# A change to a kernel

A Trainium2 kernel in raw Bass. Each change is traced through the code before it is run; then its result is given, and at the end why.

## The inputs

From the reference program:

~~~python
D_MODEL = 1024
BATCH = 1
SEQ = 2048
DEPTH = 1
DEC_BATCH = 8
DEC_SEQ = 8
PAST_LEN = 8192
PAGE_SIZE = 128
HEAD_DIM = 64
H_A = 8
Q_LORA = 384
KV_LORA = 256
QK_NOPE = 64
QK_ROPE = 32
V_HEAD = 64
H_B = 4
DILATED_PATTERNS = ((128, 1), (512, 4), (2048, 16))
WIN_MAX = 2048
ROT_DIM = HEAD_DIM // 4
H_C = 4
N_MEM = 256
MIX_A = H_A * V_HEAD
MIX_B = H_B * HEAD_DIM
MIX_C = H_C * HEAD_DIM
MIX_WIDTH = MIX_A + MIX_B + MIX_C
ROPE_THETA = 500000.0
EPS = 1e-6
Q_BLOCK = 128
ATT_SCALE = HEAD_DIM ** -0.5
MLA_SCALE = (QK_NOPE + QK_ROPE) ** -0.5
PROJ_SIZES = (Q_LORA, KV_LORA, QK_ROPE, MIX_B, MIX_B, MIX_B, MIX_C, MIX_WIDTH)
D_PROJ = sum(PROJ_SIZES)
SPLIT_POINTS = tuple(int(c) for c in np.cumsum(PROJ_SIZES)[:-1])
kernel_name = 'hymba_mla_dilated_memxattn_decode_step'
_drawn_inputs = setup_inputs
def setup_inputs(seed: int = 0) -> dict:
    key = jax.random.key(seed)
    ks = jax.random.split(key, 21)
    n_pages = PAST_LEN // PAGE_SIZE
    n_used = DEC_BATCH * n_pages
    n_pool = n_used + n_used // 4
    buf_len = min(WIN_MAX, PAST_LEN)
    def normal(k, shape, scale=1.0):
        return jax.random.normal(k, shape, jnp.float32) * scale
    def gain(k, n):
        return 1.0 + normal(k, (DEPTH, n), 0.01)
    page_table = jax.random.permutation(ks[5], n_pool)[:n_used].reshape(DEC_BATCH, n_pages).astype(jnp.int32)
    return {
        'x_prompt': normal(ks[0], (BATCH, SEQ, D_MODEL)),
        'x_sample': normal(ks[1], (DEC_BATCH, DEC_SEQ, D_MODEL)),
        'mem_prompt': normal(ks[2], (BATCH, N_MEM, D_MODEL)),
        'cache_ckv': normal(ks[3], (DEPTH, n_pool, PAGE_SIZE, KV_LORA)),
        'cache_krope': normal(ks[4], (DEPTH, n_pool, PAGE_SIZE, QK_ROPE)),
        'page_table': page_table,
        'cache_win_k': normal(ks[6], (DEPTH, DEC_BATCH, buf_len, H_B, HEAD_DIM)),
        'cache_win_v': normal(ks[7], (DEPTH, DEC_BATCH, buf_len, H_B, HEAD_DIM)),
        'cache_mem_k': normal(ks[8], (DEPTH, DEC_BATCH, N_MEM, H_C, HEAD_DIM)),
        'cache_mem_v': normal(ks[9], (DEPTH, DEC_BATCH, N_MEM, H_C, HEAD_DIM)),
        'norm_in': gain(ks[10], D_MODEL),
        'w_in': normal(ks[11], (DEPTH, D_MODEL, D_PROJ), D_MODEL ** -0.5),
        'q_a_norm': gain(ks[12], Q_LORA),
        'w_uq': normal(ks[13], (DEPTH, Q_LORA, H_A, QK_NOPE + QK_ROPE), Q_LORA ** -0.5),
        'kv_a_norm': gain(ks[14], KV_LORA),
        'w_uk': normal(ks[15], (DEPTH, KV_LORA, H_A, QK_NOPE), KV_LORA ** -0.5),
        'w_uv': normal(ks[16], (DEPTH, KV_LORA, H_A, V_HEAD), KV_LORA ** -0.5),
        'mem_norm': gain(ks[17], D_MODEL),
        'w_mem_kv': normal(ks[18], (DEPTH, D_MODEL, 2 * MIX_C), D_MODEL ** -0.5),
        'w_out': normal(ks[19], (DEPTH, MIX_WIDTH, D_MODEL), MIX_WIDTH ** -0.5),
        'norm_final': 1.0 + normal(ks[20], (D_MODEL,), 0.01),
    }
def setup_inputs(seed=0):
    import zlib
    import numpy as np
    out = dict(_drawn_inputs(seed))
    spreads = {}
    factors = {'cache_ckv': 7.248,
     'cache_krope': 8.0,
     'norm_in': 5.728,
     'q_a_norm': 8.0,
     'kv_a_norm': 5.792,
     'mem_norm': 5.769,
     'norm_final': 5.872}
    for name, (base, spread) in spreads.items():
        noise = np.random.default_rng([zlib.crc32(name.encode()), seed]).standard_normal(out[name].shape)
        drawn = base * np.exp(spread * noise) if base else spread * noise
        out[name] = jnp.asarray(drawn.astype(out[name].dtype))
    for name, factor in factors.items():
        out[name] = (out[name] * factor).astype(out[name].dtype)
    return out
~~~

## The kernel

This version passes the check below. Parts that the changes do not touch are left out, as marked.

~~~python
from collections import namedtuple
from contextlib import ExitStack
import math
import numpy as np
import concourse.bass as bass
from concourse import mybir
F32 = mybir.dt.float32
F32R = mybir.dt.float32r
I32 = mybir.dt.int32
ALU = mybir.AluOpType
ACT = mybir.ActivationFunctionType
AXX = mybir.AxisListType.X
AXY = mybir.AxisListType.XY
P = 128
D = 1024
DK = D // P
SEQ = 2048
NT_PROMPT = SEQ // P
# ... lines 19 to 22 left out
H_A, NOPE, ROPE, VH = 8, 64, 32, 64
QL, KVL = 384, 256
H_B, H_C, HD = 4, 4, 64
# ... lines 26 to 43 left out
FB_CQ, FB_CKV, FB_QC, FB_QB, FB_KB, FB_KR, FB_N = 0, 3, 5, 7, 9, 11, 12
FEATURES = FB_KR * P + ROPE
FEATURE_STORES = 4
Programs = namedtuple("Programs", "sync gpsimd tensor scalar vector")
Projected = namedtuple("Projected", "x_first mem_stored featT_stored")
WindowHooks = namedtuple("WindowHooks", "wait_stored")
FirstUnit = namedtuple("FirstUnit", "load load_third cast cast_third split split_third")
# ... lines 51 to 79 left out
def input_projection(nc, io, in_rms, mkT, mv, x_raw, ident, zero, owner, kept):
    RAW = 3
    with ExitStack() as stack:
# ... lines 83 to 91 left out
        rows = b.sb("rows", [P, 2, D])
# ... lines 93 to 97 left out
        cq, ckv, qc, kr = (feats[:, :, f * P:f * P + n] for f, n in ((FB_CQ, QL), (FB_CKV, KVL), (FB_QC, 256), (FB_KR, ROPE)))
# ... lines 99 to 141 left out
        def _(sp):
# ... lines 143 to 149 left out
            def load_x(n, u):
                sp.wait_ge(x_low, n + 1)
                sp.dma_start(x_raw[:, u, :, :], io["xT"].rearrange("(k p) t -> p k t", p=P)[:, :, bass.ds(n * P, P)]).then_inc(x_loaded[u], 16)
            def load(n, u):
                sp.wait_ge(rope_done, n + 1)
                sp.dma_start(rot[:, u, :], io["rot"][bass.ds(n * P, P), :]).then_inc(rot_loaded[u], 16)
                sp.wait_ge(rows_used, n + 1)
                sp.dma_start(rows[:, u, :], io["x"][bass.ds(n * P, P), :]).then_inc(rows_loaded[u], 16)
# ... lines 158 to 168 left out
            for k in range(2, DK):
# ... lines 170 to 172 left out
                if k == DK - 1:
                    sp.dma_start(kv_gain[:], io["kv_gain"].rearrange("(o n) -> o n", o=1).broadcast_to([P, KVL])).then_inc(consts, 16)
                    sp.dma_start(q_gain[:], io["q_gain"].rearrange("(o n) -> o n", o=1).broadcast_to([P, QL])).then_inc(consts, 16)
                    sp.dma_start(ident, io["ident"]).then_inc(consts, 16)
# ... lines 177 to 203 left out
        def _(pool):
            def store(n, u, again=True):
# ... lines 206 to 208 left out
                pool.dma_start(io["ckv_out"][t, :], ckv[:, u, :]).then_inc(stored, 16)
# ... lines 210 to 293 left out
        def _(dve):
# ... lines 295 to 305 left out
            def tile(n, k, u, acc_of, ahead=1, between=None):
# ... lines 307 to 324 left out
                dve.tensor_copy(in_rms[:, bass.ds(n, 1)], r[:, u, 0:1]).then_inc(r_done, 1)
                dve.wait_ge(staging_free, n + 1)
                dve.scalar_tensor_tensor(cq[:, u, :], acc_of[0][:, 0:QL], r[:, u, 1:2], q_gain[:], ALU.mult, ALU.mult).then_inc(dve_evac, 1)
                dve.scalar_tensor_tensor(ckv[:, u, :], acc_of[1][:, 0:KVL], r[:, u, 2:3], kv_gain[:], ALU.mult, ALU.mult).then_inc(dve_evac, 1)
# ... lines 329 to 377 left out
        def _(pe):
# ... lines 379 to 436 left out
            pe.wait_ge(rope_done, NT_PROMPT + 3)
            pe.wait_ge(act_evac, NT_PROMPT * NC + 2 * NC)
# ... lines 439 to 446 left out
class Host:
    CH, CW = 512, 256
    RAW = SEQ + 4 * CW
    KR = 8 * PAGE // P * ROPE
    EARLY, ITEMS_EARLY = 3, 2
    def __init__(self, b, zero, ident):
        self.buf, self.zero, self.ident = b.sb("buf", [P, self.RAW]), zero, ident
# ... lines 454 to 456 left out
        self.pages_loaded = [b.sem(f"page_loaded{l}") for l in range(2 * self.ITEMS_EARLY)]
        self.items_kr_loaded = [b.sem(f"item_kr_loaded{n}") for n in range(self.ITEMS_EARLY)]
        self.first_keys = b.sem("first_keys")
# ... lines 460 to 463 left out
class LatentWeights:
    CH = 512
# ... lines 466 to 488 left out
def prompt_windows_and_memory(nc, io, mkT, mv, x_raw, projected, ahead, host, owner):
    REC = 256 + 2 * H_B
    NBUF, NREC, NPROBS, PART = 4, 6, 3, SEQ // 4
# ... lines 492 to 521 left out
    with ExitStack() as stack:
# ... lines 523 to 529 left out
        ident = host.ident
# ... lines 531 to 537 left out
        outT = b.sb("outT", [P, 2, 2, P])
        scores = b.ps("scores", [P, 2, 2, H_B // 2, 2 * P])
        turned = b.ps("turned", [P, 2, H_B, 2, HD])
# ... lines 541 to 544 left out
        turned_done, turned_act, turned_dve, out_done, out_kept_act, out_kept_dve = (
            b.sem(n) for n in ("turned_done", "turned_act", "turned_dve", "out_done", "out_kept_act", "out_kept_dve"))
# ... lines 547 to 615 left out
        def gpsimd(pool):
# ... lines 617 to 657 left out
            EARLY = 6
# ... lines 659 to 670 left out
        def tensor(pe, product):
# ... lines 672 to 697 left out
            def turn(g):
                n, u = blocks_of(g), g % 2
                pe.wait_ge(turned_act, g)
                pe.wait_ge(turned_dve, g)
# ... lines 702 to 708 left out
            def value(g):
# ... lines 710 to 712 left out
                pe.wait_ge(turned_dve, g + 1)
# ... lines 714 to 718 left out
                for k in range(2):
                    for j in range(2 - n, 2):
                        for h in (2 * k, 2 * k + 1):
                            val = mv[:, j, h * HD:(h + 1) * HD] if seg == "mem" else v_tile[:, (g - NT_PROMPT) % NBUF, j, h * HD:(h + 1) * HD]
# ... lines 723 to 748 left out
        def scalar(act):
# ... lines 750 to 756 left out
            def keep_turned(g):
# ... lines 758 to 761 left out
                act.activation(probsT[:, u, :, 2 - n:, 0:HD], turned[:, 0, :, 2 - n:, :], ACT.Copy).then_inc(turned_act, 1)
            def keep_out_rows(g):
                if out_on_act[g]:
                    keep_out(act, g)
                    act.activation(outT[:, g % 2, :, :], outs[:, 0:2, :], ACT.Copy).then_inc(out_kept_act, 1)
# ... lines 767 to 773 left out
        def vector(dve):
# ... lines 775 to 789 left out
            def keep_turned(g):
# ... lines 791 to 794 left out
                dve.tensor_copy(probsT[:, u, :, 2 - n:, HD:], turned[:, 1, :, 2 - n:, :]).then_inc(turned_dve, 1)
            def keep_out_rows(g):
                if not out_on_act[g]:
                    keep_out(dve, g)
                    dve.tensor_copy(outT[:, g % 2, :, :], outs[:, 0:2, :]).then_inc(out_kept_dve, 1)
            def result(g):
                r, u = g % NREC, g % 2
                if SLOTS[g][0] == "mem":
# ... lines 803 to 807 left out
                    dve.tensor_tensor(rec[:, r, 0:256].rearrange("p (h d) -> p h d", d=HD), back[:, 0:256].rearrange("p (h d) -> p h d", d=HD),
                                      total[:, u, :].rearrange("p (h o) -> p h o", o=1).broadcast_to([P, H_B, HD]), ALU.mult).then_inc(result_done, 1)
# ... lines 810 to 823 left out
        return WindowHooks(wait_stored), Programs(sync, gpsimd, tensor, scalar, vector)
class SampleState:
    def __init__(self, b):
        rows = H_A * DEC_T
# ... lines 828 to 833 left out
        self.half_rows_of = b.sb("half_rows_of", [P, 2 * Host.ITEMS_EARLY], I32, padded=False)
# ... lines 835 to 841 left out
class PromptState:
    CH = 512
    def __init__(self, b):
        self.val = b.sb("val", [P, NT_PROMPT, H_A, VH])
# ... lines 846 to 859 left out
def prompt_latent_projections(nc, io, prompt, sample, ahead, host, owner):
    CH = 512
# ... lines 862 to 873 left out
    with ExitStack() as stack:
# ... lines 875 to 880 left out
        val, q_nope, q_rope, k_nope = prompt.val, prompt.q_nope, prompt.q_rope, prompt.k_nope
# ... lines 882 to 897 left out
        ident = host.ident
# ... lines 899 to 913 left out
        kr_loaded, kr_high, kr_low = b.sem("kr_loaded"), prompt.kr_high, prompt.kr_low
# ... lines 915 to 930 left out
        def sync(sp, before, first):
# ... lines 932 to 941 left out
            for c in range(NCK):
# ... lines 943 to 953 left out
                if c == 1:
                    sp.wait_ge(share_link, 6)
                    sp.dma_start(io["shares"].rearrange("(w p) c -> p w c", p=P), ahead.stat[:].rearrange("p w g c -> p w (g c)")).then_inc(ahead.shares_stored, 16)
                    for j in range(PG):
                        lanes = slice(P // PG * j, P // PG * (j + 1))
                        sp.dma_start(pages[lanes, 0:N_PAGES - PG + 1], io["pages"][:, j:N_PAGES - PG + 1 + j].broadcast_to([P // PG, N_PAGES - PG + 1])).then_inc(paged, 16)
# ... lines 960 to 1088 left out
        def scalar(act, first):
# ... lines 1090 to 1113 left out
            for c in range(NCK):
                for i in range(PER):
# ... lines 1116 to 1126 left out
                    if i < OUTS_V:
                        act.activation(val[:, c * 4 + i, :, :].rearrange("p h n -> p (h n)"), src, ACT.Copy).then_inc(act_kept, 1)
# ... lines 1129 to 1143 left out
        def vector(dve, first):
# ... lines 1145 to 1187 left out
            for c in range(NCK):
                if c == NCK - 1:
# ... lines 1190 to 1192 left out
                    link(dve.tensor_scalar(sample.rows_of[:], pages[:].rearrange("p (g j) -> p g j", j=PG)[:, :, 0], float(PAGE // M_ROWS), lane_row[:, 0:1], ALU.mult, ALU.add), laned, 3)
                    halves = sample.half_rows_of[:].rearrange("p (n i) -> p n i", i=2)
                    for i in range(2):
                        dve.tensor_scalar(halves[:, :, i], sample.rows_of[:, 0:host.ITEMS_EARLY], 2.0, float(i), ALU.mult, ALU.add)
                cols = slice(c * CH, (c + 1) * CH)
                for i in range(PER):
# ... lines 1199 to 1210 left out
                    if i < OUTS_V:
                        dve.tensor_copy(val[:, c * 4 + i, :, :].rearrange("p h n -> p (h n)"), src).then_inc(dve_kept, 1)
# ... lines 1213 to 1237 left out
            first.split_third(dve)
            dve.wait_ge(roped, 2 * NCK)
        return product, Programs(sync, gpsimd, tensor, scalar, vector)
def prompt_latent_attention(nc, io, prompt, sample, host, owner):
    QB = 2
    CW = QB * P
    CH = 512
    NI = SEQ // CW
    UNITS = [(m, i) for m in range(H_A // 2) for i in (range(NI) if m % 2 == 0 else reversed(range(NI)))]
    NU = len(UNITS)
    def key_blocks(i, j):
        return QB * i + j + 1
# ... lines 1250 to 1253 left out
    STEPS_OF_SCORES = [(u, j, c) for u, (m, i) in enumerate(UNITS) for j in range(QB) for c in range(chunks(i, j))]
    SCORES = [(u, j, c, s) for u, j, c in STEPS_OF_SCORES for s in range(2)]
    PAIRS = [i + 1 for m, i in UNITS]
# ... lines 1257 to 1259 left out
    unit_end = [first_of.get(u + 1, len(STEPS_OF_SCORES)) for u in range(NU)]
    score_at = {entry: n for n, entry in enumerate(SCORES)}
    rows_of_chunks = [(u, j) for u, (m, i) in enumerate(UNITS) for j in range(QB) if chunks(i, j) > 1]
    row_of_chunks = {row: n for n, row in enumerate(rows_of_chunks)}
    def groups(u):
        return -(-PAIRS[u] // 2)
    GROUPS = [(u, list(range(2 * g, min(2 * g + 2, PAIRS[u])))) for u in range(NU) for g in range(groups(u))]
    slots_of = [sum(2 * groups(v) for v in range(u)) for u in range(NU + 1)]
    SCORED_AHEAD = 2
    def scored_by(t):
        for u in range(NU):
# ... lines 1271 to 1276 left out
    def order():
# ... lines 1278 to 1285 left out
        for n in range(len(GROUPS) + 1):
# ... lines 1287 to 1289 left out
            for what in PLACES[max(len(turns), len(values))][min(end - k, 4)]:
# ... lines 1291 to 1297 left out
                elif what == "v" and values:
                    u, p = values.pop(0)
                    yield ("value", u, p)
                    if p == PAIRS[u] - 1:
# ... lines 1302 to 1307 left out
    pair_at = {(u, p): sum(PAIRS[:u]) + p for u in range(NU) for p in range(PAIRS[u])}
    def turns_until(r):
        return sum(what == "turn" for what, u, p in ring[:r])
    def last_turn(u):
        return ring_at["turn", u, PAIRS[u] - 1]
    with ExitStack() as stack:
# ... lines 1314 to 1316 left out
        probs = b.sb("probs", [P, 2, 2 * QB, SEQ])
        with ExitStack() as until_last_heads:
            even = Buffers(nc, until_last_heads, "mla", owner=owner)
            even_k_hi, even_k_lo = (even.sb(n, [P, SEQ], F32R) for n in ("even_k_hi", "even_k_lo"))
# ... lines 1321 to 1326 stand in the diff
        k_hi, k_lo = (even_k_hi, odd_k_hi), (even_k_lo, odd_k_lo)
        val, kr_parts = prompt.val, prompt.kr_parts
        turned_into = [half[:].rearrange("p (a b) t -> p a b t", a=2)[:, a, :, :] for half in (prompt.k_nope, prompt.q_nope) for a in range(2)]
        RING = len(turned_into)
        outT = b.sb("outT", [P, 2, CW])
        out = b.sb("out", [P, 2, QB, 2, VH])
        mask = b.sb("mask", [P, CH])
        zero = host.zero
        ident = host.ident
        NR = 8 * QB * 2
# ... lines 1337 to 1340 left out
        inv = b.sb("inv", [P, NR])
        scores = b.ps("scores", [P, 3, CH])
        turned = b.ps("turned", [P, 2, 2, CH])
# ... lines 1344 to 1350 left out
        ring_done, turned_act, turned_dve, pv_done, out_kept, inverted = (
            b.sem(n) for n in ("ring_done", "turned_act", "turned_dve", "pv_done", "out_kept", "inverted"))
# ... lines 1353 to 1357 left out
        def load_first(sp):
# ... lines 1359 to 1365 left out
        def load_third(sp):
# ... lines 1367 to 1369 left out
            sp.wait_ge(prompt.k_stored, 48)
# ... lines 1371 to 1382 left out
        def cast_first(act):
            act.wait_ge(host.first_loaded, 48)
            act.wait_ge(prompt.projected, LAT_KEYS)
# ... lines 1386 to 1389 left out
        def cast_third(act):
            cast_first_k(act, 2)
        def split_first(dve):
# ... lines 1393 to 1398 left out
        def split_third(dve):
            split_first_k(dve, 2)
        def sync(sp):
            def load_q(u):
# ... lines 1403 to 1406 left out
                if u == 6:
                    sp.wait_ge(prompt.qn_stored, 16 * SEQ // CH)
                    sp.wait_ge(prompt.qr_last_stored, 64)
# ... lines 1410 to 1417 left out
            def store(u):
                m, i = UNITS[u]
                sp.wait_ge(turned_dve, ring_at["back", u, 0] + 1)
# ... lines 1421 to 1423 left out
            sp.wait_ge(prompt.k_stored, 16 * SEQ // CH)
            sp.dma_start(k_raw[:, 3 * CH:], io["mla_k"][0:P, 3 * CH:]).then_inc(first_k_loaded[3], 16)
            for what, a, p in STEPS:
                if what == "score" and STEPS_OF_SCORES[a][1:] == (0, 0):
                    u = STEPS_OF_SCORES[a][0] + 2
                    if 3 < u < NU:
# ... lines 1430 to 1434 left out
            for s in range(2):
                sp.wait_ge(stored[s], 16 * (NU // 2))
        def gpsimd(pool, given_back):
            pool.wait_ge(host.mask_loaded, 16)
            pool.tensor_copy(mask[:], host.mask_ahead).then_inc(masks, 1)
            def split_q(u):
                v = u % QBUF
                if u == 1:
                    pool.wait_ge(host.second_loaded, 32)
                    pool.wait_ge(prompt.projected, LAT_KEYS)
                else:
                    pool.wait_ge(q_loaded[u % 2], 32 * (u // 2))
                if u == 2:
                    pool.wait_ge(prompt.projected, LAT_ALL)
# ... lines 1449 to 1464 left out
            for u in range(1, NU):
# ... lines 1466 to 1470 left out
                if u % NI in (5, 6) and u // NI + 1 < H_A // 2:
                    for c in (0, 1) if u % NI == 5 else (2, 3):
                        split_k(u // NI + 1, c)
# ... lines 1474 to 1479 stand in the diff
            pool.wait_ge(scores_done, 2 * unit_end[NI * (H_A // 2 - 1) - 1])
            for l in range(1, host.EARLY):
                pool.indirect_dma_start(pages_ahead[:, l - 1, :], None, ckv_rows, rows[l]).then_inc(host.pages_loaded[l], 16)
# ... lines 1483 to 1488 stand in the diff
                m, i = UNITS[u]
                if j == 0 and c == 0:
                    if u == 0:
# ... lines 1492 to 1512 left out
            def slot_free(r):
                if r >= 2:
                    pe.wait_ge(turned_act, turns_until(r - 1))
                    pe.wait_ge(turned_dve, r - 1)
            def turn(u, p):
                i = UNITS[u][1]
                r = ring_at["turn", u, p]
                pe.wait_ge(exp_done, 2 * QB * (u + 1))
                slot_free(r)
                for kb in range(2):
                    at = 2 * p + kb
                    for w in range(2 * QB):
                        s, j = divmod(w, QB)
# ... lines 1526 to 1530 left out
                        for lane in range(2):
                            rows = slice(64 * lane, 64 * lane + 64)
                            mm = pe.transpose(turned[:, r % 2, lane, (kb * 2 * QB + w) * 64:(kb * 2 * QB + w + 1) * 64],
                                              probs[rows, u % 2, w, src * P:(src + 1) * P], ident[rows, rows])
                mm.then_inc(ring_done, 1)
            def value(u, p):
                m, i = UNITS[u]
                g, r = pair_at[u, p], ring_at["turn", u, p]
                pe.wait_ge(turned_act, turns_until(r + 1))
                pe.wait_ge(turned_dve, r + 1)
                if p == 0 and u:
                    pe.wait_ge(out_kept, u)
                for kb in range(2):
                    at = 2 * p + kb
                    q0 = max(0, at - QB * i) * P
                    for s in range(2):
                        mm = pe.matmul(outs[64 * s:64 * s + 64, q0:CW], val[:, at, 2 * m + s, :],
                                       turned_into[g % RING][:, kb, s * CW + q0:(s + 1) * CW], start=at == 0, stop=at == 2 * PAIRS[u] - 1)
                mm.then_inc(pv_done, 1)
            def back(u):
                r = ring_at["back", u, 0]
# ... lines 1552 to 1558 stand in the diff
                    score(a)
                elif what == "turn":
                    turn(a, p)
                elif what == "value":
# ... lines 1563 to 1565 left out
        def kept_lanes(u, p, lane):
            g, r = pair_at[u, p], ring_at["turn", u, p]
            dst = turned_into[g % RING].rearrange("p b (j l) -> p (b j) l", l=P)[:, :, 64 * lane:64 * lane + 64]
            return dst, turned[:, r % 2, lane, :].rearrange("p (m l) -> p m l", l=64)
        def scalar(act):
            def exponentials(u, j, s):
                at, w = ((u * QB + j) * 2 + s) % NR, s * QB + j
# ... lines 1573 to 1578 left out
            def keep_turned(u, p):
                g, r = pair_at[u, p], ring_at["turn", u, p]
                act.wait_ge(ring_done, r + 1)
                if g == 0:
                    act.wait_ge(prompt.k_stored, 16 * SEQ // CH)
                if g == 2:
                    act.wait_ge(prompt.qn_stored, 16 * SEQ // CH)
                if g >= RING:
                    act.wait_ge(pv_done, g - RING + 1)
                dst, src = kept_lanes(u, p, 0)
                act.activation(dst, src, ACT.Copy).then_inc(turned_act, 1)
            def keep_out(u):
                act.wait_ge(pv_done, pair_at[u, PAIRS[u] - 1] + 1)
                if u >= 2:
                    act.wait_ge(ring_done, ring_at["back", u - 2, 0] + 1)
                act.activation(outT[:, u % 2, :], outs[:, 0:CW], ACT.Copy).then_inc(out_kept, 1)
            waiting = []
            for what, a, p in STEPS:
# ... lines 1597 to 1610 left out
                elif what == "value" and p == PAIRS[a] - 1:
                    keep_out(a)
        def vector(dve):
            def keep_scores(n):
                u, j, c, s = SCORES[n]
                i = UNITS[u][1]
                at, w, wide = ((u * QB + j) * 2 + s) % NR, s * QB + j, width(u, j, c)
# ... lines 1618 to 1621 left out
                add = mask[:, CH - wide:] if last else zero.broadcast_to([P, CH])
# ... lines 1623 to 1628 left out
            def keep_turned(u, p):
                g, r = pair_at[u, p], ring_at["turn", u, p]
                dve.wait_ge(ring_done, r + 1)
                if g == 0:
                    dve.wait_ge(prompt.k_stored, 16 * SEQ // CH)
                if g == 2:
                    dve.wait_ge(prompt.qn_stored, 16 * SEQ // CH)
                if g >= RING:
                    dve.wait_ge(pv_done, g - RING + 1)
                dst, src = kept_lanes(u, p, 1)
                dve.tensor_copy(dst, src).then_inc(turned_dve, 1)
            def finish(u):
                r, rows = ring_at["back", u, 0], slice(2 * QB * u % NR, 2 * QB * u % NR + 2 * QB)
                dve.wait_ge(exp_done, 2 * QB * (u + 1))
                dve.reciprocal(inv[:, rows], total[:, rows]).then_inc(inverted, 1)
                dve.wait_ge(inverted, u + 1)
# ... lines 1645 to 1653 stand in the diff
                    dve.wait_ge(ring_done, last_turn(NU - 5) + 1)
                    dve.wait_ge(ring_done, last_turn(NU - 3) + 1)
                if k < 4:
                    src = pages_ahead[:, 0, :] if l else host.page
                    dve.wait_ge(host.pages_loaded[l], 16)
                    dve.transpose(first_keys[:, l, half, KEYS_AT:], src[:, half * KEYS_AT:(half + 1) * KEYS_AT]).then_inc(host.first_keys, 1)
                else:
                    dve.wait_ge(host.items_kr_loaded[0], 16)
                    dve.transpose(first_keys[:, half, 0, KR_AT:KEYS_AT], host.pages_kr[half]).then_inc(host.first_keys, 1)
            dve.wait_ge(masks, 1)
            pieces = 0
            for what, a, p in STEPS:
# ... lines 1666 to 1671 left out
                elif what == "turn":
                    keep_turned(a, p)
                    if a >= NU - 2 and pieces < 6:
                        for k in range(pieces, pieces + 2):
                            turn_first_keys(k)
# ... lines 1677 to 1683 stand in the diff
        self.ckv = b.sb("ckv", [P, self.PAGES, 8, KVL])
        self.items = [self.ckv[:, i:i + 2, :, :].rearrange("p i m c -> p (i m) c") for i in range(0, self.PAGES, 2)]
        self.pairs = [self.ckv[:, i, :, :].rearrange("p (k m) c -> p k (m c)", k=2) for i in range(self.PAGES)]
# ... lines 1687 to 1690 left out
        self.junk, self.y, self.rows = spare[:, D:], self.raw[0], self.pairs[1]
        self.blocks, self.mixed = self.raw[4], self.raw[5].rearrange("p (b c j t) -> p b c j t", b=4, c=2, t=UNIT)
        self.mix = host.buf[:, SEQ:SEQ + D]
        with b.nc.sbuf_tensor("late_turned", [P, 2, 2, D], F32, side=b.side) as turned:
            self.turned = turned[:].rearrange("p i h d -> p i (h d)").rearrange("p i (m c) -> p i m c", c=KVL)
        self.x_hi, self.x_lo = (b.sb(n, [P, DK, P], F32R) for n in ("x_hi", "x_lo"))
        self.wg_hi, self.wg_lo = (b.sb(n, [P, D], F32R) for n in ("wg_hi", "wg_lo"))
        self.sample_mix = self.junk[0:NS, 0:MIX_A]
        self.gate_loaded = [b.sem(f"gate_loaded{i}") for i in range(4)]
# ... lines 1700 to 1706 stand in the diff
    NPAIR, PER_SAMPLE = NP // 2, NG // 2
    Q = H_A * DEC_T
    W = H_B * DEC_T
# ... lines 1710 to 1714 left out
    M = GK // P
    HALF = M // 2
# ... lines 1717 to 1726 left out
    rows_of = sample.rows_of
    ident = host.ident
    ident2 = b.sb("ident2", [P, Q])
    w_v = [sample.q_rot[:], sample.q_lat[:].rearrange("p r s q -> p (r s) q")[:, 0:H_A, :]]
    shared = b.sb("shared", [P, DEC_B, Q])
    latT = b.sb("latT", [P, 2, H_A, NS])
    krT = b.sb("krT", [P, 2, 2, M * ROPE])
    keysT = b.sb("keysT", [P, 2, M, KVL])
    turned = [late.turned, keysT[:]]
# ... lines 1736 to 1743 left out
    pT = b.sb("pT", [P, 2, M, Q])
    probs = b.sb("probs", [P, M, P])
# ... lines 1746 to 1760 left out
    more = b.sb("more", [P, 2, 2 * M, KVL])
    kr = b.sb("kr", [P, ITEMS, 2 * M * ROPE])
# ... lines 1763 to 1767 left out
    q_quad, q_rot, nb, total, acc = sample.q_quad, sample.q_rot, sample.nb, sample.total, sample.acc
# ... lines 1769 to 1778 left out
    q_loaded = sample.q_loaded
    k_turned, scores_done, max_done, biased, exp_done, shrunk, p_done, pT_kept, pv_done, acc_done = (
        b.sem(n) for n in ("k_turned", "scores_done", "max_done", "biased", "exp_done", "shrunk", "p_done", "pT_kept", "pv_done", "acc_done"))
# ... lines 1782 to 1791 left out
    CONSTS, EARLY, ITEMS_EARLY = 4, host.EARLY, host.ITEMS_EARLY
    def page_at(l):
        by_row = lambda page: page.rearrange("p (m c) -> p m c", c=KVL)
        if l == 0:
            return by_row(host.page)
# ... lines 1797 to 1803 stand in the diff
    LAST_EARLY = NP - 2 * ITEMS
    PAST_LINKS, WIN_LINKS = 9, 13
    K_LOADS, V_LOADS = (DEC_T + 2) * 16, (DEC_T + 3) * 16
    rider_before = lambda n: RIDES.get(n - 1)
    def kr_at(l):
        n, i = divmod(l, 2)
        return kr[:, n % ITEMS, i * M * ROPE:(i + 1) * M * ROPE] if n >= ITEMS_EARLY else host.pages_kr[l]
    def sync(sp, output):
# ... lines 1812 to 1818 left out
        def load_window(s):
# ... lines 1820 to 1822 left out
            else:
                sp.wait_ge(pv_done, EARLY)
# ... lines 1825 to 1840 left out
        for h in range(2):
            sp.dma_start(ident2[h * Q:(h + 1) * Q, :], io["ident"][h * Q:(h + 1) * Q, h * Q:(h + 1) * Q]).then_inc(consts, 16)
            sp.dma_start(swap[h * Q:(h + 1) * Q, :], io["ident"][(1 - h) * Q:(2 - h) * Q, :]).then_inc(consts, 16)
        sp.dma_start(late.gain[:], io["in_gain"]).then_inc(late.gate_loaded[0], 16)
        load_window(0)
        for s in range(1, DEC_B):
            load_window(s)
            if s + 1 < DEC_B:
                sp.wait_ge(scores_done, PER_SAMPLE * s)
                sample.load_queries(sp, io, s + 1)
# ... lines 1851 to 1855 left out
        for i in range(4):
            sp.wait_ge(pv_done, LAST_EARLY + i + 1)
# ... lines 1858 to 1872 left out
        eng.wait_ge(win_dve, DEC_B)
        eng.wait_ge(win_valued, 2 * DEC_B)
    def wait_all_used(eng):
# ... lines 1876 to 1887 stand in the diff
            if before >= ITEMS_EARLY:
                pool.wait_ge(k_turned, 6 * before)
            pool.indirect_dma_start(kr[:, u, :], None, kr_rows, rows).then_inc(item_loaded[u], 16)
# ... lines 1891 to 1897 stand in the diff
        pool.memset(ways, 1.0).then_inc(ways_set, 1)
        pool.memset(ways_mask[:], 0.0).then_inc(ways_set, 1)
        pool.wait_ge(k_turned, 6)
# ... lines 1901 to 1914 left out
        pool.tensor_tensor(first, first, late.gain[:, 0:1].broadcast_to([P, D]), ALU.mult).then_inc(late.gained, 1)
# ... lines 1916 to 1927 left out
    def keys_at(n, h):
        if n == 0:
            return first_keys[:, :, h, SEQ // 2:].rearrange("p i (m c) -> p i m c", c=KVL)
        return turned[n % 2][:, :, h * HALF:(h + 1) * HALF, :]
    def rotary_at(n, h):
        if n == 0:
            return first_keys[:, :, 0, SEQ // 2 - host.KR + h * P:SEQ // 2 - host.KR + (h + 1) * P]
# ... lines 1935 to 1940 left out
    def tensor(pe, output):
# ... lines 1942 to 1961 left out
        def wait_for_keys(n, s):
# ... lines 1963 to 1971 left out
            else:
                pe.wait_ge(host.first_keys, 6)
        def turn_probs(n):
# ... lines 1975 to 1979 left out
            for j in range(M):
                for h in range(2):
                    mm = pe.transpose(by_block[:, h, j, :], probs[h * Q:(h + 1) * Q, j, :], ident[h * Q:(h + 1) * Q, h * Q:(h + 1) * Q])
            mm.then_inc(p_done, 1)
        def value(n, lo, hi):
# ... lines 1985 to 1990 left out
            for at in range(lo, hi):
                i, j = divmod(at, HALF)
                for h in range(2):
                    mm = pe.matmul(outs[h * Q:(h + 1) * Q, 0:KVL], pT[:, h, at, :], page_at(2 * n + i)[:, h * HALF + j, :],
                                   start=at == 0, stop=at == M - 1)
                if j == HALF - 1:
                    mm.then_inc(pv_done, 1)
        def turn_rows(s, k):
# ... lines 1999 to 2004 left out
            for c in range(2):
                for m in range(tiles):
                    for r in range(2):
                        lanes = slice(r * Q, (r + 1) * Q)
                        mm = pe.transpose(scores[:, 2 * c + r, m * Q:(m + 1) * Q], k_rows[lanes, first + m, c * P:(c + 1) * P], ident[lanes, lanes])
# ... lines 2010 to 2076 left out
        for n in range(NPAIR):
# ... lines 2078 to 2094 left out
            if s is None and n:
                value(n - 1, 2, M)
# ... lines 2097 to 2104 left out
            if n in RIDES:
                turn_rows(RIDES[n], 0)
                value(n, 0, M)
# ... lines 2108 to 2110 left out
        value(NPAIR - 1, 0, M)
# ... lines 2112 to 2124 left out
        for h in range(H_A):
            for c in range(2):
                mm = pe.matmul(outs[0:NS, h * VH:(h + 1) * VH], latT[:, c, h, :], w_v[c][:, h, :], start=c == 0, stop=c == 1)
# ... lines 2128 to 2132 left out
    def scalar(act, output):
# ... lines 2134 to 2139 left out
        def keep_probs(n):
            act.wait_ge(p_done, n + 1)
            if n:
                act.wait_ge(pv_done, 2 * n)
# ... lines 2144 to 2166 left out
        for n in range(NPAIR):
# ... lines 2168 to 2178 left out
                act.activation(fall[:, :, 0:LAST], fall[:, :, 0:LAST], ACT.Exp, scale=-1.0).then_inc(fin_exp, 1)
            exponentials(n)
            keep_probs(n)
# ... lines 2182 to 2188 stand in the diff
                scale_rows(range(0, 4))
            if n == LEFT + 2:
                scale_rows(range(4, 8))
# ... lines 2192 to 2198 left out
    def vector(dve, output):
# ... lines 2200 to 2202 left out
        def turn_keys(l, k):
            if k == 0:
                if l >= 2 * ITEMS_EARLY:
                    dve.wait_ge(item_loaded[l // 2 % ITEMS], loads_of(l // 2))
                else:
                    dve.wait_ge(host.pages_loaded[l], 16)
# ... lines 2209 to 2211 left out
            if k < 2:
                some = slice(k * HALF, (k + 1) * HALF)
                dve.transpose(turned[l // 2 % 2][:, l % 2, some, :].rearrange("p m c -> p (m c)"), page_at(l)[:, some, :].rearrange("p m c -> p (m c)")).then_inc(k_turned, 1)
            else:
                dve.transpose(krT[:, l // 2 % 2, l % 2, :], kr_at(l)).then_inc(k_turned, 1)
        def maxima(n):
            s, g = divmod(n, PER_SAMPLE)
            u = n % 2
            dve.wait_ge(scores_done, n + 1)
            link(dve.tensor_reduce(gmax[:, u:u + 1], scores[:, :, 0:2 * P], AXY, ALU.max), max_done, n + 1)
            dve.tensor_scalar(nb[:, s, g + 1:g + 2], gmax[:, u:u + 1], -MLA_SCALE, nb[:, s, g:g + 1], ALU.mult, ALU.min).then_inc(biased, 1)
# ... lines 2223 to 2236 left out
        def accumulate(n):
            s = n // PER_SAMPLE
            dve.wait_ge(pv_done, 2 * n + 2)
# ... lines 2240 to 2247 left out
        def window_queries():
            dve.wait_ge(q_zero, 1)
            dve.wait_ge(win_consts, 64)
            for at, src in ((0, qbT), (W, qcT)):
                for c in range(2):
                    dve.tensor_tensor(q_side[:, c, :, at:at + W].rearrange("p s (h t) -> p s h t", t=DEC_T),
                                      src[:, c, :].rearrange("p (s o t) -> p s o t", o=1, t=DEC_T).broadcast_to([P, DEC_B, H_B, DEC_T]),
                                      own_head[:, c * H_B:(c + 1) * H_B].rearrange("p (o h u) -> p o h u", o=1, u=1).broadcast_to([P, DEC_B, H_B, DEC_T]),
# ... lines 2256 to 2281 left out
        def past_shares(some, across, k):
# ... lines 2283 to 2290 left out
            dve.tensor_tensor(shared[:, some, :], ident2[:].rearrange("p (o q) -> p o q", o=1).broadcast_to([P, count, Q]),
                              share[:, some].rearrange("p (s o) -> p s o", o=1).broadcast_to([P, count, Q]), ALU.mult).then_inc(fin_link, 1)
# ... lines 2293 to 2300 left out
        def window_shares():
# ... lines 2302 to 2308 left out
            dve.tensor_tensor(w_win[:], w_win[:], den_win[:].rearrange("q (o s) -> q o s", o=1).broadcast_to([W, 3, DEC_B]), ALU.mult).then_inc(win_link, 1)
# ... lines 2310 to 2314 left out
            link(dve.scalar_tensor_tensor(mine, moved[:, s, 0:KVL], w_win[:, 1, s:s + 1], mine, ALU.mult, ALU.add), win_link, 14 + s)
            dve.scalar_tensor_tensor(mine, acc_win[0:W, 1, s, 0:KVL], w_win[:, 2, s:s + 1], mine, ALU.mult, ALU.add).then_inc(win_dve, 1)
        for n in range(NPAIR):
            s = rider_before(n)
# ... lines 2319 to 2326 stand in the diff
                if s is not None:
                    maxima_of_rows(s, 1)
                turn_keys(2 * n + 3, 0)
                turn_keys(2 * n + 3, 1)
                turn_keys(2 * n + 3, 2)
            else:
                for at in range(0, 4):
                    combine(at)
# ... lines 2335 to 2350 stand in the diff
                past_falls(slice(0, LAST), other, 0)
                window_shares()
            if n == LEFT + 2:
                past_shares(slice(0, LAST), other, 0)
# ... lines 2355 to 2383 left out
    return SampleHooks(keysT[:].rearrange("p u (a m) c -> p (u a) (m c)", a=2), store_heads, wait_rows_used, wait_all_used), Programs(sync, gpsimd, tensor, scalar, vector)
def output_projection(nc, io, in_rms, late, host, samples, stack, owner):
# ... lines 2386 to 2390 left out
    ident = host.ident
    pats = b.sb("pats", [P, 2, 256])
    x_raw, junk, out, rows = late.x, late.junk, late.y, late.rows
# ... lines 2394 to 2448 left out
        rows = io["w_out"].rearrange(split_feature, q=4, f=UNIT)[k]
# ... lines 2450 to 2454 left out
    def sync(sp):
        def load_x(n):
            sp.wait_ge(x_low, n + 1)
            sp.dma_start(x_raw, io["xT"].rearrange("(k p) t -> p k t", p=P)[:, :, bass.ds(n * P, P)]).then_inc(x_loaded, 16)
        def load(n, u, first=False):
            t = bass.ds(n * P, P)
            sp.wait_ge(gated_done, n + 1)
            if isinstance(n, int) and n == NT_PROMPT:
# ... lines 2463 to 2480 left out
        sp.dma_start(f_gain[:], io["final_gain"].rearrange("(o n) -> o n", o=1).broadcast_to([P, D])).then_inc(consts, 16)
# ... lines 2482 to 2500 left out
    def gpsimd(pool):
# ... lines 2502 to 2511 left out
        def store(n):
            pool.wait_ge(normed, n + 3)
            pool.dma_start(io["y_out"][bass.ds(n * P, P), :], out).then_inc(stored, 16)
# ... lines 2515 to 2590 left out
    def vector(dve):
# ... lines 2592 to 2602 left out
        def split_x(n, u):
            dve.wait_ge(x_high, n + 1)
            dve.tensor_tensor(x_lo[:], x_raw, x_hi[:].bitcast(F32), ALU.subtract)
            dve.tensor_copy(rms[:, u:u + 1], in_rms[:, bass.ds(n, 1)]).then_inc(x_low, 1)
# ... lines 2607 to 2729 left out
def program(nc, io):
    with ExitStack() as stack:
# ... lines 2732 to 2736 left out
        with ExitStack() as memory_stack:
# ... lines 2738 to 2743 left out
            ident = top.sb("ident", [P, P])[:]
            projected = input_projection(nc, io, in_rms, mkT, mv, x_raw, ident, kept[:, NT:], projecting, early)
            host = Host(top, kept[:, NT:], ident)
            sample = SampleState(Buffers(nc, sample_stack, "sample", side="right", owner=keep))
            ahead = LatentWeights(Buffers(nc, ahead_stack, "ahead", side="right", owner=early), host)
            stored, windows = prompt_windows_and_memory(nc, io, mkT, mv, x_raw, projected, ahead, host, early)
        with ExitStack() as prompt_stack:
            b = Buffers(nc, prompt_stack, "prompt", owner=keep)
            prompt = PromptState(b)
# ... lines 2753 to 2782 left out
        late = LateWeights(Buffers(nc, stack.enter_context(ExitStack()), "late", owner=keep), host)
        memory = stack.enter_context(ExitStack())
# ... lines 2785 to 2809 left out
def angles(positions, half):
    inv = np.power(np.float32(500000.0), -np.arange(half, dtype=np.float32) / np.float32(half)).astype(np.float32)
    return (positions.astype(np.float32)[:, None] * inv[None, :]).astype(np.float32)
def window_multiplicity():
    rows = [16 * (16 * g + p % 16) + p // 16 for g in range(6) for p in range(P)] + list(range(1536, WIN + DEC_T))
    mult = np.zeros((DEC_T, len(rows)), np.float32)
# ... lines 2816 to 2826 left out
    mult = window_multiplicity()
# ... lines 2828 to 2839 left out
OUTS = {"y_out": (TOK, D), "ckv_out": (TOK, KVL), "kr_out": (TOK, ROPE), "wk_out": (TOK, 256), "wv_out": (TOK, 256),
        "mk_out": (NMEM, 256), "mv_out": (NMEM, 256)}
def kernel(x_prompt, x_sample, mem_prompt, cache_ckv, cache_krope, page_table, cache_win_k, cache_win_v,
# ... lines 2843 to 2855 left out
    data = {
        "x": x, "xT": x.T, "mem": f(mem_prompt)[0], "memT": f(mem_prompt)[0].T,
        "w_in": w[:, order], "w_gate": w[:, 1696:], "w_mem": f(w_mem_kv)[0], "w_out": f(w_out)[0],
        "in_gain": column(norm_in[0]), "mem_gain": column(mem_norm[0]),
        "q_gain": f(q_a_norm)[0], "kv_gain": f(kv_a_norm)[0], "final_gain": f(norm_final),
        "w_uq": uq, "w_uk": f(w_uk)[0].transpose(1, 0, 2), "w_uv": f(w_uv)[0].transpose(1, 0, 2),
# ... lines 2862 to 2869 left out
    arrays, io = {}, {}
# ... lines 2871 to 2873 left out
        io[name] = nc.dram_tensor(f"in_{name}", a.shape, mybir.dt.from_np(a.dtype), kind="ExternalInput").ap()
    for name, shape in OUTS.items():
        io[name] = nc.dram_tensor(name, shape, F32, kind="ExternalOutput").ap()
    for name, shape in SCRATCH.items():
        io[name] = nc.dram_tensor(name, shape, F32).ap()
    program(nc, io)
    res = run_bass_kernel_spmd(nc, [arrays], core_ids=[0]).results[0]
    y, ckv, kr, wk, wv, mk, mvo = (np.asarray(res[n]) for n in OUTS)
# ... lines 2882 to 2888 left out
~~~

## The check

Each version is built for the chip and then run in the instruction-level simulator with its race detector on. The run must end, and the outputs must be finite and agree with the reference within bounds. A version can fail by a data race, a semaphore race, a deadlock, NaN or inf, wrong values, a read of memory that it has not written, or a refusal by the build. The simulator fills memory that was never written with NaN and refuses most reads of bytes that still belong to an earlier tile.

## Change 1, to the kernel above

~~~diff
--- before.py
+++ after.py
@@ -1321,6 +1321,8 @@
         pages_ahead = b.sb("pages_ahead", [P, Host.EARLY - 1, SEQ])
         first_keys = probs[:, 1, :, :].rearrange("p (i h) t -> p i h t", i=2)
         KEYS_AT, KR_AT = SEQ // 2, SEQ // 2 - host.KR
+        FAR = NT_PROMPT // 2
+        page_far = prompt.val[:, FAR:FAR + 4, :, :].rearrange("p b h d -> p (b h d)")
         q_parts = b.sb("q_parts", [P, QBUF, 4, CW], F32R)
         odd_k_hi, odd_k_lo = (b.sb(n, [P, SEQ], F32R) for n in ("odd_k_hi", "odd_k_lo"))
         qn_hi, qn_lo, qr_hi, qr_lo = (q_parts[:, :, n, :] for n in range(4))
@@ -1474,6 +1476,7 @@
             ckv_rows = io["cache_ckv"].rearrange("n (r m) c -> (n r) (m c)", m=8 * PAGE // P)
             kr_rows = io["cache_kr"].rearrange("n (r m) d -> (n r) (m d)", m=16 * PAGE // P)
             rows = [bass.IndirectOffsetOnAxis(ap=sample.half_rows_of[:, l:l + 1], axis=0) for l in range(host.EARLY)]
+            last_rows = bass.IndirectOffsetOnAxis(ap=sample.half_rows_of[:, host.EARLY:host.EARLY + 1], axis=0)
             item_rows = [bass.IndirectOffsetOnAxis(ap=sample.rows_of[:, n:n + 1], axis=0) for n in range(host.ITEMS_EARLY)]
             pool.wait_ge(k_ready, 4 * (H_A // 2 - 1))
             pool.indirect_dma_start(host.page, None, ckv_rows, rows[0]).then_inc(host.pages_loaded[0], 16)
@@ -1483,6 +1486,9 @@
             pool.wait_ge(q_ready, 2 * (NU - 1))
             for n in range(host.ITEMS_EARLY):
                 pool.indirect_dma_start(host.items_kr[n], None, kr_rows, item_rows[n]).then_inc(host.items_kr_loaded[n], 16)
+            last_far = NU - 1 - FAR // (2 * QB)
+            pool.wait_ge(pv_done, pair_at[last_far, PAIRS[last_far] - 1] + 1)
+            pool.indirect_dma_start(page_far, None, ckv_rows, last_rows).then_inc(host.pages_loaded[host.EARLY], 16)
         def tensor(pe):
             def score(k):
                 u, j, c = STEPS_OF_SCORES[k]
@@ -1552,7 +1558,9 @@
                 pe.wait_ge(out_kept, u + 1)
                 slot_free(r)
                 for j in range(QB):
-                    mm = pe.transpose(turned[:, r % 2, 0, j * P:(j + 1) * P], outT[:, u % 2, j * P:(j + 1) * P], ident)
+                    for s in range(2):
+                        rows = slice(64 * s, 64 * s + 64)
+                        mm = pe.transpose(turned[:, r % 2, s, j * VH:(j + 1) * VH], outT[rows, u % 2, j * P:(j + 1) * P], ident[rows, rows])
                 mm.then_inc(ring_done, 1)
             for what, a, p in STEPS:
                 if what == "score":
@@ -1645,9 +1653,9 @@
                 dve.wait_ge(ring_done, r + 1)
                 if u >= 2:
                     dve.wait_ge(stored[u % 2], 16 * (u // 2))
-                dve.tensor_tensor(out[:, u % 2, :, :, :].rearrange("p j s d -> p (j s) d"),
-                                  turned[:, r % 2, 0, 0:QB * P].rearrange("p (w d) -> p w d", d=VH),
-                                  inv[:, rows].rearrange("p (w o) -> p w o", o=1).broadcast_to([P, 2 * QB, VH]), ALU.mult).then_inc(turned_dve, 1)
+                dve.tensor_tensor(out[:, u % 2, :, :, :].rearrange("p j s d -> p s j d"),
+                                  turned[:, r % 2, :, 0:QB * VH].rearrange("p s (j d) -> p s j d", d=VH),
+                                  inv[:, rows].rearrange("p (j s o) -> p s j o", s=2, o=1).broadcast_to([P, 2, QB, VH]), ALU.mult).then_inc(turned_dve, 1)
             def turn_first_keys(k):
                 l, half = divmod(k, 2)
                 if k == 0:
@@ -1677,7 +1685,7 @@
                         pieces += 2
                 elif what == "back":
                     finish(a)
-        return FirstUnit(load_first, load_third, cast_first, cast_third, split_first, split_third), (pages_ahead, first_keys), Programs(sync, gpsimd, tensor, scalar, vector)
+        return FirstUnit(load_first, load_third, cast_first, cast_third, split_first, split_third), (pages_ahead, first_keys, page_far), Programs(sync, gpsimd, tensor, scalar, vector)
 class LateWeights:
     PAGES = 4
     def __init__(self, b, host):
@@ -1700,7 +1708,7 @@
         self.x_loaded, self.w_low = b.sem("x_loaded"), b.sem("w_low")
         self.x_high, self.x_low, self.gained, self.w_high, self.mix_stored = (b.sem(n) for n in ("x_high", "x_low", "gained", "w_high", "mix_stored"))
 def sample_attention(nc, io, sample, late, host, ahead, stack, memory, owner):
-    pages_ahead, first_keys = ahead
+    pages_ahead, first_keys, page_far = ahead
     GK = 8 * PAGE
     NG = PAST // GK
     NP = DEC_B * NG
@@ -1797,7 +1805,7 @@
         if l < EARLY:
             return by_row(pages_ahead[:, l - 1, :])
         if l < 2 * ITEMS_EARLY:
-            return late.ckv[:, l - 1, :, :]
+            return by_row(page_far)
         n, i = divmod(l, 2)
         return items[n % ITEMS][:, i * M:(i + 1) * M, :]
     loads_of = lambda n: 32 * ((n - ITEMS_EARLY) // ITEMS + 1)
@@ -1876,12 +1884,8 @@
         eng.wait_ge(out_kept, 1)
         eng.wait_ge(win_stored, 16 * 2 * H_B)
     def gpsimd(pool):
-        half_rows = io["cache_ckv"].rearrange("n (r m) c -> (n r) (m c)", m=M)
         ckv_rows = io["cache_ckv"].rearrange("n (r m) c -> (n r) (m c)", m=2 * M)
         kr_rows = io["cache_kr"].rearrange("n (r m) d -> (n r) (m d)", m=2 * M)
-        def load_half(l):
-            rows = bass.IndirectOffsetOnAxis(ap=sample.half_rows_of[:, l:l + 1], axis=0)
-            pool.indirect_dma_start(page_at(l).rearrange("p m c -> p (m c)"), None, half_rows, rows).then_inc(host.pages_loaded[l], 16)
         def load_item(n):
             u, before = n % ITEMS, n - ITEMS
             rows = bass.IndirectOffsetOnAxis(ap=rows_of[:, n:n + 1], axis=0)
@@ -1891,7 +1895,6 @@
             if before >= 1:
                 pool.wait_ge(pv_done, 2 * before + 2)
             pool.indirect_dma_start(items[u].rearrange("p m c -> p (m c)"), None, ckv_rows, rows).then_inc(item_loaded[u], 16)
-        load_half(EARLY)
         for n in range(ITEMS_EARLY, ITEMS + 1):
             load_item(n)
         pool.wait_ge(scores_done, 1)
@@ -2182,7 +2185,7 @@
             if n in RIDES:
                 keep_keys(RIDES[n], 0)
                 keep_keys(RIDES[n], 1)
-            if n == 1:
+            if n == 2:
                 act.wait_ge(ways_link, 1)
                 act.activation(ways, ways, ACT.Ln).then_inc(ways_log, 1)
             if n == LEFT + 1:
@@ -2319,8 +2322,6 @@
             ahead = n + 1 < NPAIR
             if s is not None:
                 maxima_of_rows(s, 0)
-            if n == 0:
-                maxima(n)
             if ahead:
                 for k in range(3):
                     turn_keys(2 * n + 2, k)
@@ -2335,16 +2336,15 @@
                 keep_merged(0)
             if n == LEFT + 1:
                 window_falls()
-            if n:
-                maxima(n)
+            maxima(n)
             if s is not None:
                 accumulate_rows(s, 0)
                 accumulate_rows(s, 1)
             elif n:
                 accumulate(n - 1)
-            if n == 1:
+            if n == 2:
                 window_queries()
-            if n == 2:
+            if n == 3:
                 window_mask()
             if n == LEFT + 1:
                 keep_other()
~~~

### Trace

1. The hunks in order.
- `FAR = 8`; `page_far` is a view of `prompt.val[:, 8:12]`, 4·8·64 = 2048 floats per partition.
- `last_rows` is column 3 of `sample.half_rows_of`.
- Attention `gpsimd`: a new `pv_done` wait, then a gather into `page_far` that increments `pages_loaded[3]`.
- `back`: one full transpose per `j` becomes two 64-row transposes, into `turned[:, r % 2, s, ...]`.
- `finish`: reads both `s` parts of `turned`, with views reordered to `p s j d`.
- The return tuple and its unpacking carry `page_far`; `page_at(3)` returns it.
- Sample `gpsimd`: `half_rows`, `load_half` and the call `load_half(EARLY)` are removed.
- Sample `scalar`: the `Ln` moves from `n == 1` to `n == 2`.
- Sample `vector`: `maxima(0)` moves behind the `turn_keys` of pair 1; `window_queries` and `window_mask` move one trip later.

2. Shapes and indices of the gather. `ckv_rows` has m = 8·128/128 = 8, so a row is 8·256 = 2048 floats, equal to `page_far`. `half_rows_of` has `2 * Host.ITEMS_EARLY` = 4 columns. The loop `for i in range(2)` over `halves[:, :, i]` writes all four, and column 3 is item 1, half 1, the column `load_half(3)` used. `pages_loaded` has 4 entries, so index 3 exists and gets one increment of 16, which `turn_keys(3, 0)` waits for with `dve.wait_ge(host.pages_loaded[l], 16)`. An indirect DMA from the Pool queue into SBUF is legal.

3. Does the gather overwrite `val` blocks that a later matmul of the attention phase reads? NI = 2048/256 = 8 and NU = 32. Units 24 to 31 have m = 3, odd, so i runs 7 down to 0. `last_far` = 31 − 8 // 4 = 29, whose i is 2.
- `value(u, p)` reads `val[:, at, ...]` with `at = 2 * p + kb` and p < i + 1, so `at` ≤ 2i + 1.
- Unit 24 (i = 7) reads 0 to 15, unit 26 (i = 5) 0 to 11, unit 27 (i = 4) 0 to 9, unit 28 (i = 3) 0 to 7, unit 29 0 to 5, units 30 and 31 less.
- The last reader of blocks 8 to 11 is unit 27.
- PAIRS sums to 36 per head pair. `pair_at[29, 2]` = 108 + 8 + 7 + 6 + 5 + 4 + 2 = 140, so the wait is `pv_done` ≥ 141 of a total 144.
- Unit 27 ends at count 108 + 26 = 134. The Trainium skill (PSUM — Partial Sum Buffer) states that matmuls start and complete in program order, and each `value` increments on its last matmul.
The count 141 therefore covers unit 27, provided `value` calls run in unit order, which the existing waits on `pair_at[...] + 1` assume. The wait is later than needed and it closes the suspicion.

4. Can that wait deadlock? It is the last printed wait on Pool in the attention phase and follows `pool.wait_ge(q_ready, 2 * (NU - 1))`, so Pool's splits for all units are already done. The values of units up to 29 need scores, exponentials and turns, and none of those waits on `pages_loaded[3]`. `turn_first_keys` waits only on `pages_loaded[0]`, `[1]` and `items_kr_loaded[0]`, all issued before the new wait. The count 141 is reachable.

5. `back` and PSUM. `turned` is `[P, 2, 2, CH]` with CH = 512 floats, so each `(slot, lane)` is one 2 KiB bank.
- s = 0 reads `outT` rows 0 to 63 and writes lane 0; s = 1 reads rows 64 to 127 and writes lane 1.
- The input is 64 × 128, the output 128 partitions × 64 columns at `j * VH`, with `ident[rows, rows]` starting on the same partition as the data.
- The same page warns that different row tiles must not write one bank together. Here each row tile has its own bank, and the two `j` of one lane share a row tile.
- The single increment on the last transpose covers the others by completion order.

6. Lane 1 of the slot is new for `back`: who last read it, and who writes it next? For entry r − 2 a turn, DVE read lane 1 and ACT lane 0. `slot_free(r)` waits `turned_act` ≥ `turns_until(r - 1)` and `turned_dve` ≥ r − 1. `turned_dve` rises once per ring entry, in `keep_turned` or `finish`, so entry r − 2 is fully read. After a back, `finish` reads both lanes and increments `turned_dve`, and `slot_free(r + 2)` waits for r + 1. ACT does not read a back slot, so no second engine meets DVE in those banks. Both directions are ordered.

7. Values in `finish`. Old layout: `turned` columns `(j s d)`, since column `j * P + 64 * s + d` held `outT` row `64 * s + d`. New: `turned[p, s, j * 64 + d]` = `outT[64 * s + d, j * 128 + p]`, for columns 0 to 127 of both lanes, all written by `back`. `inv` is indexed `(u * QB + j) * 2 + s`, which is `(j s)`, and the new view splits `(j s o)` and presents `s j o`. For j = 1, s = 0 it takes offset 2, as the old `w` = 2 did. The destination `out[j, s, d]` is viewed as `s j d`. Each operand has three free dimensions, and only one tensor input is in PSUM. The products match the old ones.

8. Lifetime of `page_far` in the sample phase. `val` belongs to `prompt_stack`, and `late` and the buffers of `sample_attention` are allocated after that stack closes. If one of them lands on these bytes, its first write must follow the last read of page 3 (`turn_keys(3, k)` and `value(1, ...)`). The allocator `Buffers`, the `given_back` handling and the buffer list are left out, so the placement cannot be formed. One printed wait bears on reuse: `sp.wait_ge(pv_done, EARLY)` in `load_window` is 3 and covers pages 0 to 2 only, while page 3 is counted at `pv_done` = 4. Its target is left out. `val` is the first buffer of `PromptState`, and blocks 8 to 11 are bytes 16384 to 24575 of it. `late.ckv` is the first late buffer, with 8192-byte pages, so its page 2, the old `late.ckv[:, l - 1]` for l = 3, spans offsets 16384 to 24575 too. The offsets agree, which is what keeps the waits for page 3 valid if both start at one base.

9. The removed `load_half` held no waits. Its write into `late.ckv[:, 2]` is gone, and no printed line reads that page as page 3 now. `load_item` keeps `pool.wait_ge(pv_done, 2 * before + 2)`, which is 4 for `before` = 1 and so covers page 3.

10. `maxima(0)` now follows `turn_keys(2, ·)` and `turn_keys(3, ·)`. These wait for pages 2 and 3, issued in the earlier phase, and the other waits of `turn_keys` are left out. For n ≥ 1 this order already held, and pair 1 writes `turned[1]`, which pair 0 does not use, as `keys_at(0)` reads `first_keys`. `link(..., max_done, n + 1)` still runs once per n in order. Pool's `wait_ge(k_turned, 6)` is met earlier.

11. The window set-up shifts together: `Ln` from 1 to 2, `window_queries` 1 to 2, `window_mask` 2 to 3, so their relative order is kept. A consumer at a trip before 3 could deadlock or read early. `RIDES` and those waits are left out.

12. Weighing. No printed line gives a certain fault. The riskiest new access with a printed guard is the gather into `prompt.val[:, 8:12]`, closed by `pool.wait_ge(pv_done, pair_at[last_far, PAIRS[last_far] - 1] + 1)`. The remaining risks, in order, are a read of `page_far` after its stack has closed or a collision with a late buffer, then a cycle from the shifted window set-up. Neither is shown by the printed code. The forecast is a pass.

Verdict before the run: it passes the check (chance of passing: 66 in 100).

### Result

The version passed the check.

## Why change 1 passed

A near version read memory that it had not written, or went out of bounds:

~~~text
RuntimeError: Attempt to read data for sbuf tensor late_ckv (id: 134) accessed memory that's potentially conflicting with
  - prompt_val (line 60, 
~~~

From that version to this one:

~~~diff
--- before.py
+++ after.py
@@ -1323,4 +1323,5 @@
         KEYS_AT, KR_AT = SEQ // 2, SEQ // 2 - host.KR
         FAR = NT_PROMPT // 2
+        page_far = prompt.val[:, FAR:FAR + 4, :, :].rearrange("p b h d -> p (b h d)")
         q_parts = b.sb("q_parts", [P, QBUF, 4, CW], F32R)
         odd_k_hi, odd_k_lo = (b.sb(n, [P, SEQ], F32R) for n in ("odd_k_hi", "odd_k_lo"))
@@ -1488,6 +1489,5 @@
             last_far = NU - 1 - FAR // (2 * QB)
             pool.wait_ge(pv_done, pair_at[last_far, PAIRS[last_far] - 1] + 1)
-            far_values = val[:, FAR:FAR + 4, :, :].rearrange("p b h d -> p (b h d)")
-            pool.indirect_dma_start(far_values, None, ckv_rows, last_rows).then_inc(host.pages_loaded[host.EARLY], 16)
+            pool.indirect_dma_start(page_far, None, ckv_rows, last_rows).then_inc(host.pages_loaded[host.EARLY], 16)
         def tensor(pe):
             def score(k):
@@ -1686,5 +1686,5 @@
                 elif what == "back":
                     finish(a)
-        return FirstUnit(load_first, load_third, cast_first, cast_third, split_first, split_third), (pages_ahead, first_keys), Programs(sync, gpsimd, tensor, scalar, vector)
+        return FirstUnit(load_first, load_third, cast_first, cast_third, split_first, split_third), (pages_ahead, first_keys, page_far), Programs(sync, gpsimd, tensor, scalar, vector)
 class LateWeights:
     PAGES = 4
@@ -1709,5 +1709,5 @@
         self.x_high, self.x_low, self.gained, self.w_high, self.mix_stored = (b.sem(n) for n in ("x_high", "x_low", "gained", "w_high", "mix_stored"))
 def sample_attention(nc, io, sample, late, host, ahead, stack, memory, owner):
-    pages_ahead, first_keys = ahead
+    pages_ahead, first_keys, page_far = ahead
     GK = 8 * PAGE
     NG = PAST // GK
@@ -1806,5 +1806,5 @@
             return by_row(pages_ahead[:, l - 1, :])
         if l < 2 * ITEMS_EARLY:
-            return late.ckv[:, l - 1, :, :]
+            return by_row(page_far)
         n, i = divmod(l, 2)
         return items[n % ITEMS][:, i * M:(i + 1) * M, :]
~~~

The most fragile place is the hand-over of page 3 between phases. Pool's gather now runs inside `prompt_latent_attention` and fills `prompt.val[:, FAR:FAR + 4, :, :]`, blocks 8 to 11, and the sample phase reads that page later.

The deciding rule is the checker's, and the message shows it: most reads under one tensor's name are refused while the bytes still belong to an earlier tensor. The near version wrote through `far_values`, a view of `val`, but `page_at` returned `late.ckv[:, l - 1, :, :]`. The message names that pair, a read of `late_ckv` in conflict with `prompt_val`, so the two tensors overlap in SBUF. The reader is likely `turn_keys(3, 0)`; the message does not name the instruction.

This version passes `page_far` through the tuple, and `return by_row(page_far)` reads under the name that wrote the bytes. In the original kernel the `late.ckv` line was safe because `load_half(EARLY)` wrote `page_at(l)` under that same name first.

The overwrite of `val` is ordered by `pool.wait_ge(pv_done, pair_at[last_far, PAIRS[last_far] - 1] + 1)`, which is 141, while unit 27, the last reader of these blocks, ends at 134. Whether the near version's read would have met the right bytes on a chip is not run.

The trace in hindsight. The forecast was right. Steps 1, 3 and 9 decided it: the wait of 141 covers unit 27's end at 134, and page 3 is written and read as `page_far`. Step 4 is false in one clause: `turn_first_keys` does not wait only on the three loads, since at `k == 0` it also waits on `ring_done` for `last_turn(NU - 5)` and `last_turn(NU - 3)`. Its conclusion stands, as the run ended without a deadlock. The trace never stated that matching names are what the checker demands; the near run shows it. Step 8 rested on the left-out allocator: the message confirms that `late_ckv` overlaps `prompt_val`, not that both start at one base. Steps 10 and 11 rested on left-out waits and `RIDES`. The pass settles, for the simulator only, the read after `prompt_stack` closes, the collision with late buffers and the cycle from the shifted window set-up.

To carry over. When a load is moved into an earlier phase and lands in a buffer of that phase, check that the later reads use the view that the load wrote, not a later tensor assumed to sit on the same bytes. Also count the wait that puts the load behind the last reader of the blocks it overwrites.
